# A change to a kernel

A Trainium2 kernel in Tile for eight cores. Each change is traced through the code before it is run; then its result is given, and at the end why.

## The inputs

From the reference program:

~~~python
D_MODEL = 4096
BATCH = 1
SEQ = 256
DEPTH = 1
POOL_WINDOWS = (2, 4, 8, 16)
POOL_GROUPS = 4
POOL_WIDTH = D_MODEL // 2
POOL_GROUP_DIM = POOL_WIDTH // POOL_GROUPS
HEAD_DIM = 128
N_Q_HEADS = D_MODEL // 256
N_KV_HEADS = N_Q_HEADS // 4
GQA_GROUP = N_Q_HEADS // N_KV_HEADS
NSA_WIDTH = N_Q_HEADS * HEAD_DIM
KV_WIDTH = N_KV_HEADS * HEAD_DIM
N_NSA_BRANCHES = 3
CMP_BLOCK = 32
CMP_STRIDE = 16
SLC_BLOCK = 64
SLC_TOPK = 16
WINDOW = 512
Q_BLOCK = 128
N_MERGE = 2
IN_WIDTHS = (POOL_WIDTH, POOL_WIDTH, NSA_WIDTH, NSA_WIDTH, KV_WIDTH, KV_WIDTH, KV_WIDTH, KV_WIDTH, KV_WIDTH, KV_WIDTH, N_NSA_BRANCHES * N_Q_HEADS, N_MERGE * D_MODEL)
IN_WIDTH = 2 * POOL_WIDTH + 2 * NSA_WIDTH + 6 * KV_WIDTH + N_NSA_BRANCHES * N_Q_HEADS + N_MERGE * D_MODEL
EPS = 1e-6
NEG_INF = -1e30
FORCED_SCORE = 1e6
kernel_name = 'hybrid_pool_nsa_gated_trunk'
_drawn_inputs = setup_float32
def setup_float32(seed: int = 0) -> dict:
    key = jax.random.key(0)
    ks = jax.random.split(key, 16)
    def nrm(k, shape, s):
        return jax.random.normal(k, shape, jnp.float32) * s
    return {
        'x': nrm(ks[0], (BATCH, SEQ, D_MODEL), 1.0),
        'norm_g': 1.0 + nrm(ks[1], (DEPTH, D_MODEL), 0.02),
        'w_in': nrm(ks[2], (DEPTH, D_MODEL, IN_WIDTH), D_MODEL ** -0.5),
        'merge_bias': nrm(ks[3], (DEPTH, N_MERGE, D_MODEL), 0.01),
        'pool_w': nrm(ks[4], (DEPTH, POOL_GROUPS, POOL_GROUP_DIM, POOL_GROUP_DIM), POOL_GROUP_DIM ** -0.5),
        'pool_scale': 1.0 + nrm(ks[5], (DEPTH, POOL_WIDTH), 0.1),
        'q_norm_g': 1.0 + nrm(ks[6], (DEPTH, HEAD_DIM), 0.02),
        'k_norm_g': 1.0 + nrm(ks[7], (DEPTH, N_NSA_BRANCHES, HEAD_DIM), 0.02),
        'cmp_pe': nrm(ks[8], (DEPTH, 2, CMP_BLOCK, HEAD_DIM), 0.1),
        'cmp_w1': nrm(ks[9], (DEPTH, 2, CMP_BLOCK * HEAD_DIM, HEAD_DIM), (CMP_BLOCK * HEAD_DIM) ** -0.5),
        'cmp_b1': nrm(ks[10], (DEPTH, 2, HEAD_DIM), 0.01),
        'cmp_w2': nrm(ks[11], (DEPTH, 2, HEAD_DIM, HEAD_DIM), HEAD_DIM ** -0.5),
        'w_pool_up': nrm(ks[12], (DEPTH, POOL_WIDTH, D_MODEL), POOL_WIDTH ** -0.5),
        'w_nsa_up': nrm(ks[13], (DEPTH, NSA_WIDTH, D_MODEL), NSA_WIDTH ** -0.5),
        'w_out': nrm(ks[14], (DEPTH, D_MODEL, D_MODEL), D_MODEL ** -0.5),
    }
def setup_float32(seed=0):
    import zlib
    import numpy as np
    out = dict(_drawn_inputs(seed))
    spreads = {}
    factors = {'norm_g': 6.14,
     'merge_bias': 36.201,
     'q_norm_g': 8.0,
     'k_norm_g': 8.0,
     'cmp_pe': 6.917,
     'cmp_b1': 27.772}
    for name, (base, spread) in spreads.items():
        noise = np.random.default_rng([zlib.crc32(name.encode()), seed]).standard_normal(out[name].shape)
        drawn = base * np.exp(spread * noise) if base else spread * noise
        out[name] = jnp.asarray(drawn.astype(out[name].dtype))
    for name, factor in factors.items():
        out[name] = (out[name] * factor).astype(out[name].dtype)
    return out
def setup_inputs():
    return {k: jnp.asarray(v).astype(jnp.bfloat16) for k, v in setup_float32(0).items()}
~~~

## The kernel

This version passes the check below. Parts that the changes do not touch are left out, as marked.

~~~python
from contextlib import ExitStack
import ml_dtypes
import numpy as np
from concourse import bass, mybir
F32 = mybir.dt.float32
F16 = mybir.dt.float16
ENG = mybir.EngineType
BF = mybir.dt.bfloat16
ALU = mybir.AluOpType
ACTF = mybir.ActivationFunctionType
AX = mybir.AxisListType
EPS = 1e-6
NEG = -1e30
T = 256
KT = 32
C_PU, C_PZ, C_Q, C_NZ, C_KV, C_G, C_M = 0, 2048, 4096, 6144, 8192, 11264, 11312
FA, FP = 3, 5
POOLF0 = 4 * FA * 128
def input_shard_spec():
    return {}
def const_tables():
    p = np.arange(128)[:, None]
    f = np.zeros((4, 128, 4 + 2 + 512 + 32 + 128 + 5), np.float32)
    for h in range(4):
        for j in range(4):
            f[h, :, j] = 2.0 ** (-8.0 * (4 * h + j + 1) / 16)
    f[:, :, 4] = (np.arange(128) >= 31)[None]
    f[:, :, 5] = 1.0
    for t in range(2):
        tok = t * 128 + p
        key = np.arange(256)[None]
        f[:, :, 6 + t * 256:6 + (t + 1) * 256] = np.where(key <= tok, key - tok, NEG)
        end = np.arange(15)[None] * 16 + 31
        f[:, :, 518 + t * 16:518 + t * 16 + 15] = np.where(end <= tok, end - tok, NEG)
    f[:, :, 550:678] = np.eye(128)
    for h in range(4):
        for i in range(5):
            f[h, :, 678 + i] = 1.0 if (h * 5 + i) // 4 in (1, 3) else 0.0
    ident = np.eye(128).astype(ml_dtypes.bfloat16)
    a = np.zeros((4, 128, 2, 256), np.float64)
    for g, w in enumerate((2, 4, 8, 16)):
        for t in range(256):
            lo = max(t + 1 - w, 0)
            for s in range(lo, t + 1):
                a[g, s % 128, s // 128, t] += 1.0 / (t + 1 - lo)
            a[g, t % 128, t // 128, t] -= 1.0
    return f, ident, a.reshape(4, 128, 512).astype(ml_dtypes.bfloat16)
def kernel(tc, ins, outs):
# ... lines 49 to 55 left out
    cf, cid, ca = const_tables()
    cf_d = nc.inline_tensor(cf, name="cf")
    cid_d = nc.inline_tensor(cid, name="cid")
    ca_d = nc.inline_tensor(ca, name="ca")
    with ExitStack() as es:
        P = es.enter_context(tc.sbuf_pool(name="main", bufs=1))
        xgT = P.tile([128, KT, T], BF, name="xgT")
        every = P.tile([128, 8, 4, T], BF, name="every")
        mine = P.tile([128, 4, T], BF, name="mine")
        yk = P.tile([128, 2 * 8 * FP * 128], BF, name="yk")
        yall = [yk[:, i * 5120:(i + 1) * 5120].rearrange("p (s a f) -> p s a f", s=8, a=FP) for i in range(2)]
        kvall = yk[:].bitcast(F16).rearrange("p (s u f) -> p s u f", s=8, u=5)
        kvunit = yk[:].bitcast(F16).rearrange("p (u f) -> p u f", u=40)
        late = xgT[:].rearrange("p a b -> p (a b)")
        ymine = [late[:, i * 640:(i + 1) * 640].rearrange("p (a b) -> p a b", a=FP) for i in range(2)]
        pg = late[:, 1280:2560].bitcast(F32).rearrange("p (a b) -> p a b", a=FP)
        xres = late[:, 2560:3584].rearrange("p (a b) -> p a b", a=2)
        osz = [(0, 0, 512), (1, 0, 256), (1, 256, 256)]
        oall = [v.rearrange("p (r f) -> p r f", r=8) for v in
                (late[:, 4096:8192], every[:].rearrange("p s a f -> p (s a f)")[:, 0:2048], every[:].rearrange("p s a f -> p (s a f)")[:, 2048:4096])]
        omine = [mine[:].rearrange("p a f -> p (a f)")[:, o:o + n] for o, n in ((0, 512), (512, 256), (768, 256))]
        kcall = P.tile([128, 8, 16], F16, name="kcall")
        kcmine = P.tile([128, 16], F16, name="kcmine")
        gvec = P.tile([32, 128], BF, name="gvec")
        gT = P.tile([128, 32], F32, name="gT")
        vecs = P.tile([128, 128], BF, name="vecs")
        vT = P.tile([128, 128], F32, name="vT")
        ident = P.tile([128, 128], BF, name="ident")
        identf = P.tile([128, 128], F32, name="identf")
        ss = P.tile([128, 2, 8], F32, name="ss")
        rstd = P.tile([128, 2], F32, name="rstd")
        rstd_bc = P.tile([128, T], F32, name="rstd_bc")
        mh = P.tile([128, 2, FP], F32, name="mh")
        th = P.tile([128, 2, FP, T], F16, name="th")
        mhalf = P.tile([128, 16], F32, name="mhalf")
        nc.vector.memset(mhalf[:], -0.5)
        nc.vector.memset(kcmine[:], 0.0)
        warm = P.tile([128, 512], BF, name="warm")
        nc.vector.memset(warm[:], 0.0)
        ones = P.tile([128, 1], BF, name="ones")
        nc.vector.memset(ones[:], 1.0)
        W = es.enter_context(tc.sbuf_pool(name="w", bufs=10))
        xc = []
        for i in range(2):
            xw = W.tile([128, 4096], BF, name="wt", tag="wt")
            xc += [xw[:, j * 1024:(j + 1) * 1024].rearrange("p (t c) -> p t c", t=2) for j in range(4)]
        def xload(c):
            nc.sync.dma_start(out=xc[c], in_=x[:, c * 512:(c + 1) * 512].rearrange("(t p) c -> p t c", p=128))
        nc.scalar.dma_start(out=gvec[:], in_=ins["norm_g"][0, :].rearrange("(k p) -> k p", p=128))
        nc.scalar.dma_start(out=ident[:], in_=cid_d[:, :])
        xload(0)
        xload(1)
        with tc.psum_pool(name="warmp", bufs=1) as WP:
            wps = WP.tile([128, 512], F32, name="wps")
            for i in range(9):
                nc.tensor.matmul(wps[:], lhsT=warm[:, 0:128], rhs=warm[:], start=True, stop=True)
        pid = nc.partition_id()
        h = pid // 2
        with tc.collective(replica_groups=[list(range(8))], sems=10,
                           shared_outs=[every[:], kcall[:], yk[:], xgT[:]]) as cc:
            s_kc, s_gp, s_kv = cc.sems[0:3]
            s_y = cc.sems[3:5]
            s_o = cc.sems[5:8]
            s_gn = cc.sems[8:10]
            def program(attn):
                nf = FA if attn else FP
                f0 = h * (FA * 128) if attn else h * (FP * 128) + POOLF0
                with ExitStack() as st:
                    S = st.enter_context(tc.sbuf_pool(name="arm", bufs=1))
                    TMP = st.enter_context(tc.sbuf_pool(name="tmp", bufs=2))
                    nmm = 4 if attn else 6
                    MM = st.enter_context(tc.psum_pool(name="mm", bufs=nmm))
                    MS = st.enter_context(tc.psum_pool(name="ms", bufs=8 - nmm))
                    st.enter_context(tc.manual_schedule(engines={ENG.PE, ENG.Activation, ENG.DVE, ENG.SP, ENG.Pool}))
                    def bank():
                        return MM.tile([128, 512], F32, name="mm", tag="mm")
                    def misc(dt=F32):
                        return MS.tile([128, 512 if dt == F32 else 1024], dt, name="ms", tag="ms")
                    gated = []
                    def wtile():
                        t = W.tile([128, 4096], BF, name="wt", tag="wt")
                        if gated:
                            gated[0] -= 1
                            if gated[0] < 0:
                                gated.clear()
                                nc.gpsimd.memset(t[:, 0:1], 0.0)
                        return t
                    def chunks(n, ncol):
                        m = 4096 // ncol
                        return [(k, min(m, n - k)) for k in range(0, n, m)]
                    def rows(src, r0, nk, c0, ncol):
                        return src[r0:r0 + nk * 128, bass.ds(c0, ncol)].rearrange("(k p) c -> p k c", p=128)
                    def wload(src, r0, c0, ncol, nk):
                        v = wtile()[:, :nk * ncol].rearrange("p (k c) -> p k c", k=nk)
                        nc.sync.dma_start(out=v, in_=rows(src, r0, nk, c0, ncol))
                        return v
                    def fill(gen, n):
                        for _ in range(n):
                            if next(gen, None) is None:
                                return
                    def drain(gen):
                        for _ in gen:
                            pass
# ... lines 159 to 171 left out
                    nc.gpsimd.dma_start(out=identf[:], in_=cf_d[0, :, 550:678])
                    if attn:
                        cst = S.tile([128, 683], F32, name="cst")
                        nc.gpsimd.dma_start(out=cst[:], in_=cf_d[bass.ds(h, 1), :, :].rearrange("o p c -> p (o c)"))
                    else:
                        am = S.tile([128, 2, 256], BF, name="am")
# ... lines 178 to 189 left out
                    def xtrans(c):
                        ps = misc(BF)
                        for k in range(4):
                            for t in range(2):
                                nc.tensor.transpose(ps[:, k * 256 + t * 128:k * 256 + t * 128 + 128], xc[c][:, t, k * 128:(k + 1) * 128], ident[:])
                        for k in range(4):
                            kt = c * 4 + k
                            if k % 2 == 0:
                                nc.vector.tensor_scalar(out=xgT[:, kt, :], in0=ps[:, k * 256:(k + 1) * 256], scalar1=gT[:, kt:kt + 1], scalar2=None, op0=ALU.mult)
                            else:
                                nc.scalar.activation(xgT[:, kt, :], ps[:, k * 256:(k + 1) * 256], ACTF.Copy, scale=gT[:, kt:kt + 1])
                    def xsq(c):
                        junk = TMP.tile([128, 1024], BF, name="junk", tag="ptb")
                        nc.scalar.activation(junk[:, 0:512], xc[c][:, 0, :], ACTF.Square, accum_out=ss[:, 0, c:c + 1])
                        junk2 = TMP.tile([128, 2, T], F32, name="junk2", tag="sb1")[:].rearrange("p a b -> p (a b)")
                        nc.vector.tensor_tensor_reduce(out=junk2, in0=xc[c][:, 1, :], in1=xc[c][:, 1, :], scale=1.0, scalar=0.0, op0=ALU.mult, op1=ALU.add, accum_out=ss[:, 1, c:c + 1])
                    def mm_t(acc, wk, kt, nb):
                        for i in range(nb):
                            nc.tensor.matmul(acc[i // 2][:, (i % 2) * 256:(i % 2) * 256 + 256], lhsT=wk[:, i * 128:(i + 1) * 128], rhs=xgT[:, kt, :],
                                             start=(kt == 0 and i % 2 == 0), stop=(kt == 31), skip_group_check=True)
                    def mm_tok(acc, wk, kt, ncol):
                        for t in range(2):
                            nc.tensor.matmul(acc[t][:, 0:ncol], lhsT=xgT[:, kt, t * 128:(t + 1) * 128], rhs=wk[:, 0:ncol], start=(kt == 0), stop=(kt == 31))
                    def half_of(acc, i):
                        return acc[i // 2][:, (i % 2) * 256:(i % 2) * 256 + 256]
                    acc = [misc(), misc()] if attn else [bank(), bank()]
                    xtrans(0)
                    xsq(0)
                    for c in range(8):
# ... lines 219 to 226 left out
                        for k in range(4):
                            kt = c * 4 + k
                            (mm_t if attn else mm_tok)(acc, wc[c // 2][:, kt % 8, :], kt, 4 if attn else 512)
                    def group_t(src, src_c, ncol, post, parts=None):
                        nb = ncol // 128
                        acc = [bank() for _ in range((nb + 1) // 2)]
# ... lines 233 to 244 left out
                    sz = S.tile([128, 4, T], F32, name="sz")
                    def post_z(i, ps):
                        zs = TMP.tile([128, T], F32, name="zs", tag="zs")
                        nc.vector.tensor_tensor(zs[:], ps, rstd_bc[:], op=ALU.mult)
                        tz = TMP.tile([128, T], F32, name="tz", tag="tz")
                        nc.scalar.activation(tz[:], zs[:], ACTF.Tanh, scale=0.5)
                        nc.vector.scalar_tensor_tensor(out=sz[:, i, :], in0=tz[:], scalar=1.0, in1=zs[:], op0=ALU.add, op1=ALU.mult)
                    rb = S.tile([128, 2, 128], F32, name="rb")
                    def rstd_calc():
                        s2 = S.tile([128, 2], F32, name="s2")
                        nc.vector.tensor_reduce(out=s2[:], in_=ss[:], axis=AX.X, op=ALU.add)
                        nc.vector.tensor_scalar(out=s2[:], in0=s2[:], scalar1=1.0 / 4096, scalar2=EPS, op0=ALU.mult, op1=ALU.add)
                        nc.gpsimd.tensor_tensor(rstd[:], s2[:], mhalf[:, 0:2], op=ALU.pow)
                        for t in range(2):
                            nc.vector.tensor_copy(rb[:, t, :], rstd[:, t:t + 1].broadcast_to([128, 128]))
                    def rstd_spread():
                        psr = misc()
                        for t in range(2):
                            nc.tensor.matmul(psr[:, t * 128:(t + 1) * 128], lhsT=rb[:, t, :], rhs=identf[:], start=True, stop=True)
                        nc.vector.tensor_copy(rstd_bc[:], psr[:, 0:256])
                    def mgroups():
                        for m in range(2):
                            def post_m(i, ps, m=m):
                                ms = TMP.tile([128, T], F32, name="ms_", tag="zs")
                                nc.vector.tensor_tensor(ms[:], ps, rstd_bc[:], op=ALU.mult)
                                nc.scalar.activation(th[:, m, i, :], ms[:], ACTF.Tanh, scale=0.5, bias=mh[:, m, i:i + 1])
                            yield from group_t(w_in, C_M + m * 4096 + f0, nf * 128, post_m)
                    def hidden(ckv):
                        Mt = S.tile([128, 32, 16], BF, name="Mt")
                        cv = ckv[:].rearrange("p (n l) -> p l n", l=16)
                        for hf in range(2):
                            nc.vector.tensor_tensor(Mt[:, hf * 16:(hf + 1) * 16, 0:15], cv[:, :, hf:hf + 15],
                                                    vT[:, V_PE + hf * 16:V_PE + hf * 16 + 16].rearrange("p (l o) -> p l o", o=1).broadcast_to([128, 16, 15]), op=ALU.add)
                        return Mt
                    def hidden_mm(Mt, w1):
                        psh = misc()
                        for l in range(32):
                            nc.tensor.matmul(psh[:, 0:15], lhsT=w1[:, l, :], rhs=Mt[:, l, 0:15], start=(l == 0), stop=(l == 31))
                        hs = S.tile([128, 16], F32, name="hs")
                        nc.vector.tensor_scalar(out=hs[:, 0:15], in0=psh[:, 0:15], scalar1=vT[:, V_B1 + ci:V_B1 + ci + 1], scalar2=None, op0=ALU.add)
                        ht = S.tile([128, 16], F32, name="ht")
                        nc.scalar.activation(ht[:, 0:15], hs[:, 0:15], ACTF.Tanh, scale=0.5)
                        nc.vector.tensor_scalar(out=ht[:, 0:15], in0=ht[:, 0:15], scalar1=0.5, scalar2=0.5, op0=ALU.mult, op1=ALU.add)
                        hid = S.tile([128, 16], BF, name="hid")
                        nc.vector.tensor_tensor(hid[:, 0:15], ht[:, 0:15], hs[:, 0:15], op=ALU.mult)
                        return hid
                    def w12():
                        w1 = wtile()[:].rearrange("p (l c) -> p l c", l=32)
                        nc.sync.dma_start(out=w1, in_=ins["cmp_w1"][0, ci].rearrange("(l p) c -> p l c", p=128))
                        w2 = S.tile([128, 128], BF, name="w2")
                        nc.sync.dma_start(out=w2[:], in_=ins["cmp_w2"][0, ci])
                        return w1, w2
                    kg = S.tile([128, 3], F32, name="kg")
                    if attn:
                        qh = S.tile([128, 4, T], BF, name="qh")
                        ql = S.tile([128, 4, T], BF, name="ql")
                        kv = S.tile([128, 5, T], F16, name="kv")
                        sq = kv[:, 0:4, :].bitcast(BF)
                        akv = [[bank(), bank()], [misc(), misc()]]
                        gt = S.tile([128, 2, 4, 3], F32, name="gt")
                        kvmine = S.tile([128, 5, 2, 128], F16, name="kvmine")
                        rstd_calc()
                        gw = S.tile([128, KT, 12], BF, name="gw")
                        nc.sync.dma_start(out=gw[:], in_=rows(w_in, 0, KT, h * 12 + C_G, 12))
                        wkv = []
                        for k0, nk in chunks(32, 652):
# ... lines 311 to 313 left out
                            wkv += [wv[:, k, :] for k in range(nk)]
                        def kvgroup():
                            for kt in range(KT):
                                for t in range(2):
                                    for i, (c0, n) in enumerate(((0, 384), (384, 268))):
                                        nc.tensor.matmul(akv[i][t][:, 0:n], lhsT=xgT[:, kt, t * 128:(t + 1) * 128], rhs=wkv[kt][:, c0:c0 + n], start=(kt == 0), stop=(kt == 31))
                                yield 1
                        def kvp(u, t):
                            return akv[0][t][:, u * 128:(u + 1) * 128] if u < 3 else akv[1][t][:, (u - 3) * 128:(u - 2) * 128]
                        for j in range(4):
                            a = half_of(acc, j)
                            nc.scalar.activation(sq[:, j, :], a, ACTF.Square)
                            nc.vector.tensor_copy(qh[:, j, :], a)
                            nc.vector.tensor_tensor(ql[:, j, :], a, qh[:, j, :], op=ALU.subtract)
                        kvg = kvgroup()
                        fill(kvg, 12)
                        rstd_spread()
                        nc.vector.tensor_scalar(out=kg[:], in0=vT[:, V_KG:V_KG + 3], scalar1=vT[:, V_QG:V_QG + 1], scalar2=None, op0=ALU.mult)
                        r2 = S.tile([128, 2], F32, name="r2")
                        nc.vector.tensor_tensor(r2[:], rstd[:], rstd[:], op=ALU.mult)
                        rh = S.tile([128, 2], F32, name="rh")
# ... lines 335 to 339 left out
                        cn = S.tile([128, 4, 2], F32, name="cn")
                        cq = S.tile([128, 4, 2], F32, name="cq")
                        def rms_coef(dst, ssq, tmp, n, mul):
                            nc.vector.tensor_tensor(tmp, ssq, r2[:].rearrange("p (o b) -> p o b", o=1).broadcast_to([128, n, 2]), op=ALU.mult)
                            nc.vector.tensor_scalar(out=tmp, in0=tmp, scalar1=1.0 / 128, scalar2=EPS, op0=ALU.mult, op1=ALU.add)
                            nc.gpsimd.tensor_tensor(dst, tmp, mhalf[:, 0:n * 2].rearrange("p (a b) -> p a b", b=2), op=ALU.pow)
                        rms_coef(cq[:], psn[:, 0:8].rearrange("p (a b) -> p a b", b=2), cn[:], 4, None)
                        nc.vector.tensor_tensor(cq[:], cq[:], rstd[:].rearrange("p (o b) -> p o b", o=1).broadcast_to([128, 4, 2]), op=ALU.mult)
                        nc.vector.tensor_scalar(out=cq[:], in0=cq[:], scalar1=128.0 ** -0.5, scalar2=None, op0=ALU.mult)
                        bias = S.tile([128, 4, 512], F32, name="bias")
                        bc = S.tile([128, 4, 32], F32, name="bc")
# ... lines 351 to 354 left out
                        ksq = S.tile([128, 5, 2], F32, name="ksq")
                        for t in range(2):
                            for i, n in ((0, 3), (1, 2)):
                                ksb = TMP.tile([128, 2, T], F32, name="ksb", tag="sb1")[:].rearrange("p a b -> p (a b)")[:, 0:n * 128]
# ... lines 359 to 363 left out
                        kn = S.tile([128, 5, 2], F32, name="kn")
                        ck = S.tile([128, 5, 2], F32, name="ck")
                        rms_coef(ck[:], ksq[:], kn[:], 5, None)
                        nc.vector.tensor_scalar(out=ck[:], in0=ck[:], scalar1=-1.0, scalar2=None, op0=ALU.add)
                        nc.vector.tensor_tensor(ck[:], ck[:], cst[:, 678:683].rearrange("p (a o) -> p a o", o=1).broadcast_to([128, 5, 2]), op=ALU.mult)
# ... lines 369 to 378 left out
                        w1, w2 = w12()
                        cc.wait_inc(s_kv, 8, acquire=[kvall])
                        cc.wait_inc(s_kc, 8, acquire=[kcall[:]])
                        kcT = S.tile([128, 1, 16], F16, name="kcT")
                        nc.vector.tensor_copy(kcT[:], kcall[:, bass.ds(h * 2 + 1, 1), :])
# ... lines 384 to 390 left out
                        identh = S.tile([128, 128], F16, name="identh")
                        nc.vector.tensor_copy(identh[:], ident[:])
                        def qk(ps, j, t, rhs):
                            nc.tensor.matmul(ps, lhsT=qh[:, j, t * 128:(t + 1) * 128], rhs=rhs, start=True, stop=False)
                            nc.tensor.matmul(ps, lhsT=ql[:, j, t * 128:(t + 1) * 128], rhs=rhs, start=False, stop=True)
# ... lines 396 to 404 left out
                        kT = S.tile([128, 2, T], F16, name="kT")
                        for i in range(2):
                            nc.vector.tensor_scalar(out=kT[:, i, :], in0=pkt[:, i * 256:(i + 1) * 256], scalar1=kg[:, 1 + i:2 + i], scalar2=None, op0=ALU.mult)
                        cvv = S.tile([128, T], BF, name="cvv")
                        nc.scalar.copy(cvv[:], pkt[:, 512:768])
                        sc = S.tile([128, 4, 2, 16], F32, name="sc")
# ... lines 411 to 415 left out
                        mc = S.tile([128, 8], F32, name="mc")
# ... lines 417 to 421 left out
                        def stA(j):
                            for t in range(2):
                                K = 128 * (t + 1)
                                ps = misc()
                                v = ps[:, 0:2 * K].rearrange("p (b k) -> p b k", b=2)
                                for b in range(2):
                                    qk(v[:, b, :], j, t, kT[:, b, 0:K])
                                sbs[j, t] = v
                        def stB1(j):
                            for t in range(2):
                                K = 128 * (t + 1)
                                sb = TMP.tile([128, 2, K], F32, name="sb", tag=f"sb{t}")
                                nc.vector.scalar_tensor_tensor(out=sb[:], in0=sbs[j, t], scalar=cq[:, j, t:t + 1],
                                                               in1=bias[:, j:j + 1, t * 256:t * 256 + K].broadcast_to([128, 2, K]), op0=ALU.mult, op1=ALU.add)
                                nm = TMP.tile([128, 2], F32, name="nm", tag=f"nm{t}")
                                nc.vector.tensor_reduce(out=nm[:], in_=sb[:], axis=AX.X, op=ALU.max, negate=True)
                                sums = TMP.tile([128, 2], F32, name="sums", tag=f"sums{t}")
                                for b in range(2):
                                    nc.scalar.activation(sb[:, b, :], sb[:, b, :], ACTF.Exp, bias=nm[:, b:b + 1], accum_out=sums[:, b:b + 1])
                                sbs[j, t] = (sb, sums)
                        def stB2(j):
                            for t in range(2):
                                K = 128 * (t + 1)
                                sb, sums = sbs[j, t]
                                nc.vector.reciprocal(sums[:], sums[:])
                                nc.vector.tensor_tensor(sums[:], sums[:], gt[:, t, j, 1:3], op=ALU.mult)
                                pb = TMP.tile([128, 2, K], BF, name="pb", tag=f"pb{t}")
                                for b in range(2):
                                    nc.vector.tensor_scalar(out=pb[:, b, :], in0=sb[:, b, :], scalar1=sums[:, b:b + 1], scalar2=None, op0=ALU.mult)
                                sbs[j, t] = pb
                        def stC(j):
                            pt = misc(BF)
                            for t in range(2):
                                pb = sbs[j, t]
                                for b in range(2):
                                    for kb_ in range(t + 1):
                                        o = b * 384 + (t * 128 if kb_ == 0 else 256)
                                        nc.tensor.transpose(pt[:, o:o + 128], pb[:, b, kb_ * 128:(kb_ + 1) * 128], ident[:])
                                nc.tensor.transpose(pt[0:15, 768 + t * 128:768 + (t + 1) * 128], pcb[:, j * 2 + t, 0:15], ident[:])
                            ptb = TMP.tile([128, 1024], BF, name="ptb", tag="ptb")
                            nc.scalar.copy(ptb[:, 0:768], pt[:, 0:768])
                            nc.scalar.copy(ptb[0:15, 768:1024], pt[0:15, 768:1024])
                            sbs[j] = ptb
                        def stD(j):
                            ptb = sbs[j]
                            po = misc()
                            nc.tensor.matmul(po[:, 0:256], lhsT=vc[0:15, :], rhs=ptb[0:15, 768:1024], start=True, stop=False)
                            for b in range(2):
                                nc.tensor.matmul(po[:, 0:256], lhsT=kv[:, 2 + 2 * b, 0:128], rhs=ptb[:, b * 384:b * 384 + 256], start=False, stop=False)
                                nc.tensor.matmul(po[:, 128:256], lhsT=kv[:, 2 + 2 * b, 128:256], rhs=ptb[:, b * 384 + 256:b * 384 + 384], start=False, stop=(b == 1))
                            nc.vector.scalar_tensor_tensor(out=mine[:, j, :], in0=po[:, 0:256], scalar=0.5, in1=sz[:, j, :], op0=ALU.mult, op1=ALU.mult)
# ... lines 473 to 477 left out
                        sm = S.tile([128, 8], F32, name="sm")
# ... lines 479 to 483 left out
                        pcb = S.tile([128, 8, 16], BF, name="pcb")
# ... lines 485 to 489 left out
                        for j in range(4):
                            stC(j)
                            if j == 0:
                                psc = misc()
                                nc.tensor.matmul(psc[0:15, 0:128], lhsT=hid[:, 0:15], rhs=w2[:], start=True, stop=True)
                                vc = S.tile([16, 128], BF, name="vc")
# ... lines 496 to 506 left out
                    else:
                        u = S.tile([128, 2, 512], BF, name="u")
# ... lines 509 to 513 left out
                        sch = S.tile([128, 4], F32, name="sch")
# ... lines 515 to 518 left out
                        ckk = S.tile([128, T], BF, name="ckk")
                        def post_k(i, ps):
                            nc.vector.tensor_tensor(ckk[:], ps, rstd_bc[:], op=ALU.mult)
                        drain(group_t(w_in, None, 128, post_k, parts=(h * 128 + C_KV,)))
# ... lines 523 to 530 left out
                        kcf = S.tile([16, 128], F32, name="kcf")
                        ks2 = S.tile([16, 2], F32, name="ks2")
# ... lines 533 to 535 left out
                        kcb = S.tile([16, 128], F32, name="kcb")
# ... lines 537 to 543 left out
                        pw = S.tile([128, 4, 512], BF, name="pw")
                        nc.sync.dma_start(out=pw[:], in_=ins["pool_w"][0, bass.ds(h, 1), :, :].rearrange("o (k p) c -> p (o k) c", p=128))
                        mT = S.tile([128, 4, T], BF, name="mT")
# ... lines 547 to 552 left out
                        fill(mg, 16)
                        cc.wait_inc(s_kv, 8, acquire=[kvall])
                        nc.gpsimd.tensor_copy(mine[:, 3, 0:4], kvall[:, 0::2, 0, 0])
                        for ob in range(4):
# ... lines 557 to 560 left out
                        cc.remote_dma_broadcast_einops(every[:], mine[:], remote_sem=s_gp, repeat="R p a f -> S p R a f")
                        cc.wait_inc(s_kc, 8, acquire=[kcall[:]])
                        drain(mg)
                    upw = []
# ... lines 565 to 569 left out
                    nc.sync.dma_start(out=xres, in_=x[:, bass.ds(pid * 512, 512)].rearrange("(t p) c -> p t c", p=128))
                    cc.wait_inc(s_gp, 8, acquire=[every[:, 1::2]])
                    for i in range(2):
                        cc.wait_inc(s_gn[i], 8, acquire=[every[:, 0::2, 2 * i:2 * i + 2]])
                    for half in range(2):
                        hs_ = slice(half * 128, half * 128 + 128)
                        bk = [bank() for _ in range(nf)]
                        for b in range(nf):
                            for kt in range(16):
                                nc.tensor.matmul(bk[b][:, 0:128], lhsT=upw[kt][:, b * 128:(b + 1) * 128], rhs=every[:, 2 * (kt // 4) + 1, kt % 4, hs_], start=(kt == 0), stop=(kt == 15))
                            nc.vector.scalar_tensor_tensor(out=pg[:, b, :], in0=th[:, 0, b, hs_], scalar=1.0, in1=bk[b][:, 0:128], op0=ALU.add, op1=ALU.mult)
                        for b in range(nf):
                            for kt in range(16):
                                nc.tensor.matmul(bk[b][:, 128:256], lhsT=upw[16 + kt][:, b * 128:(b + 1) * 128], rhs=every[:, 2 * (kt // 4), kt % 4, hs_], start=(kt == 0), stop=(kt == 15))
                            yt = TMP.tile([128, 128], F32, name="yt", tag="yt")
                            nc.vector.scalar_tensor_tensor(out=yt[:], in0=th[:, 1, b, hs_], scalar=1.0, in1=bk[b][:, 128:256], op0=ALU.add, op1=ALU.mult)
                            nc.vector.tensor_tensor(ymine[half][:, b, :], yt[:], pg[:, b, :], op=ALU.add)
                        cc.remote_dma_broadcast_einops(yall[half][:, :, 0:nf, :], ymine[half][:, 0:nf, :], remote_sem=s_y[half], repeat="R p a f -> S p R a f")
                        cc.wait_inc(s_y[half], 16, acquire=[yall[half]])
                    for oi, (half, c0, ncol) in enumerate(osz):
                        ps = bank()
                        for kt in range(32):
                            if kt < 4 * FA:
                                slot, b = 2 * (kt // FA), kt % FA
                            else:
                                slot, b = 2 * ((kt - 4 * FA) // FP) + 1, (kt - 4 * FA) % FP
                            nc.tensor.matmul(ps[:, 0:ncol], lhsT=yall[half][:, slot, b, :], rhs=wout[kt // 8][:, kt % 8, c0:c0 + ncol], start=(kt == 0), stop=(kt == 31))
                        nc.vector.scalar_tensor_tensor(out=omine[oi], in0=ps[:, 0:ncol], scalar=0.5, in1=xres[:, half, c0:c0 + ncol], op0=ALU.mult, op1=ALU.add)
                        cc.remote_dma_broadcast_einops(oall[oi], omine[oi], remote_sem=s_o[oi], repeat="R p f -> S p R f")
                        cc.wait_inc(s_o[oi], 16, acquire=[oall[oi]])
            with tc.If(pid % 2 == 0) as cmp:
                program(True)
            with cmp.Else():
                program(False)
        for oi, (half, c0, ncol) in enumerate(osz):
            nc.sync.dma_start(out=out[half * 128:half * 128 + 128, :].rearrange("p (r f) -> p r f", r=8)[:, :, c0:c0 + ncol], in_=oall[oi])
~~~

## The check

Each version is built for the chip and then run in the instruction-level simulator with its race detector on. The run must end, and the outputs must be finite and agree with the reference within bounds. A version can fail by a data race, a semaphore race, a deadlock, NaN or inf, wrong values, a read of memory that it has not written, or a refusal by the build. The simulator fills memory that was never written with NaN and refuses most reads of bytes that still belong to an earlier tile. Tile gives a tile its slot at its first write; tiles of one tag take their slots in the order in which the code first writes them, while other ready work may be reordered; a deadlock over slots is found when the kernel is built. The race detector takes semaphore waits and drains, with what follows from them, as order. Queue order serves between TensorE's matmuls and transposes, except in the row-tile case below; on another engine it does not order a compute instruction's write after an earlier compute instruction's read, whatever the distance. It also counts as data races, when nothing orders them, two engines on one PSUM bank and 32-partition quadrant, reads included; two matmuls from different row tiles of one tiling mode into one bank and quadrant; and two Pool instructions in which different Q7 cores both read or both write the same 16 partitions, the cores being counted from each operand's start partition. A wait on an engine's compute instruction covers its earlier compute instructions. Most reads of SBUF or PSUM bytes last written under another tensor's name are refused, padding included.

## Change 1, to the kernel above

~~~diff
--- before.py
+++ after.py
@@ -2,6 +2,7 @@
 import ml_dtypes
 import numpy as np
 from concourse import bass, mybir
+from concourse.masks import make_identity
 F32 = mybir.dt.float32
 F16 = mybir.dt.float16
 ENG = mybir.EngineType
@@ -20,7 +21,7 @@
     return {}
 def const_tables():
     p = np.arange(128)[:, None]
-    f = np.zeros((4, 128, 4 + 2 + 512 + 32 + 128 + 5), np.float32)
+    f = np.zeros((4, 128, 4 + 2 + 512 + 32 + 5), np.float32)
     for h in range(4):
         for j in range(4):
             f[h, :, j] = 2.0 ** (-8.0 * (4 * h + j + 1) / 16)
@@ -32,11 +33,9 @@
         f[:, :, 6 + t * 256:6 + (t + 1) * 256] = np.where(key <= tok, key - tok, NEG)
         end = np.arange(15)[None] * 16 + 31
         f[:, :, 518 + t * 16:518 + t * 16 + 15] = np.where(end <= tok, end - tok, NEG)
-    f[:, :, 550:678] = np.eye(128)
     for h in range(4):
         for i in range(5):
-            f[h, :, 678 + i] = 1.0 if (h * 5 + i) // 4 in (1, 3) else 0.0
-    ident = np.eye(128).astype(ml_dtypes.bfloat16)
+            f[h, :, 550 + i] = 1.0 if (h * 5 + i) // 4 in (1, 3) else 0.0
     a = np.zeros((4, 128, 2, 256), np.float64)
     for g, w in enumerate((2, 4, 8, 16)):
         for t in range(256):
@@ -44,7 +43,7 @@
             for s in range(lo, t + 1):
                 a[g, s % 128, s // 128, t] += 1.0 / (t + 1 - lo)
             a[g, t % 128, t // 128, t] -= 1.0
-    return f, ident, a.reshape(4, 128, 512).astype(ml_dtypes.bfloat16)
+    return f, a.reshape(4, 128, 512).astype(ml_dtypes.bfloat16)
 def kernel(tc, ins, outs):
     nc = tc.nc
     x = ins["x"][0]
@@ -53,9 +52,8 @@
     w_nu = ins["w_nsa_up"][0]
     w_o = ins["w_out"][0]
     out = outs[0][0]
-    cf, cid, ca = const_tables()
+    cf, ca = const_tables()
     cf_d = nc.inline_tensor(cf, name="cf")
-    cid_d = nc.inline_tensor(cid, name="cid")
     ca_d = nc.inline_tensor(ca, name="ca")
     with ExitStack() as es:
         P = es.enter_context(tc.sbuf_pool(name="main", bufs=1))
@@ -68,12 +66,12 @@
         kvunit = yk[:].bitcast(F16).rearrange("p (u f) -> p u f", u=40)
         late = xgT[:].rearrange("p a b -> p (a b)")
         ymine = [late[:, i * 640:(i + 1) * 640].rearrange("p (a b) -> p a b", a=FP) for i in range(2)]
-        pg = late[:, 1280:2560].bitcast(F32).rearrange("p (a b) -> p a b", a=FP)
-        xres = late[:, 2560:3584].rearrange("p (a b) -> p a b", a=2)
-        osz = [(0, 0, 512), (1, 0, 256), (1, 256, 256)]
+        pg = late[:, 1280:3840].bitcast(F32).rearrange("p (a b) -> p a b", a=FP)
+        xres = P.tile([128, 2, 512], BF, name="xres")
+        osz = [(0, 0, 512), (1, 0, 384), (1, 384, 128)]
         oall = [v.rearrange("p (r f) -> p r f", r=8) for v in
-                (late[:, 4096:8192], every[:].rearrange("p s a f -> p (s a f)")[:, 0:2048], every[:].rearrange("p s a f -> p (s a f)")[:, 2048:4096])]
-        omine = [mine[:].rearrange("p a f -> p (a f)")[:, o:o + n] for o, n in ((0, 512), (512, 256), (768, 256))]
+                (late[:, 4096:8192], every[:].rearrange("p s a f -> p (s a f)")[:, 0:3072], every[:].rearrange("p s a f -> p (s a f)")[:, 3072:4096])]
+        omine = [mine[:].rearrange("p a f -> p (a f)")[:, o:o + n] for o, n in ((0, 512), (512, 384), (896, 128))]
         kcall = P.tile([128, 8, 16], F16, name="kcall")
         kcmine = P.tile([128, 16], F16, name="kcmine")
         gvec = P.tile([32, 128], BF, name="gvec")
@@ -82,6 +80,8 @@
         vT = P.tile([128, 128], F32, name="vT")
         ident = P.tile([128, 128], BF, name="ident")
         identf = P.tile([128, 128], F32, name="identf")
+        identh = P.tile([128, 128], F16, name="identh")
+        warmf = P.tile([128, 1], F32, name="warmf")
         ss = P.tile([128, 2, 8], F32, name="ss")
         rstd = P.tile([128, 2], F32, name="rstd")
         rstd_bc = P.tile([128, T], F32, name="rstd_bc")
@@ -102,21 +102,24 @@
         def xload(c):
             nc.sync.dma_start(out=xc[c], in_=x[:, c * 512:(c + 1) * 512].rearrange("(t p) c -> p t c", p=128))
         nc.scalar.dma_start(out=gvec[:], in_=ins["norm_g"][0, :].rearrange("(k p) -> k p", p=128))
-        nc.scalar.dma_start(out=ident[:], in_=cid_d[:, :])
+        make_identity(nc, ident[:])
+        nc.vector.tensor_copy(identf[:], ident[:])
+        nc.vector.tensor_copy(identh[:], ident[:])
+        nc.scalar.activation(warmf[:], warm[:, 0:1], ACTF.Exp)
         xload(0)
         xload(1)
         with tc.psum_pool(name="warmp", bufs=1) as WP:
             wps = WP.tile([128, 512], F32, name="wps")
-            for i in range(9):
+            for i in range(11):
                 nc.tensor.matmul(wps[:], lhsT=warm[:, 0:128], rhs=warm[:], start=True, stop=True)
         pid = nc.partition_id()
         h = pid // 2
-        with tc.collective(replica_groups=[list(range(8))], sems=10,
+        with tc.collective(replica_groups=[list(range(8))], sems=12,
                            shared_outs=[every[:], kcall[:], yk[:], xgT[:]]) as cc:
             s_kc, s_gp, s_kv = cc.sems[0:3]
-            s_y = cc.sems[3:5]
-            s_o = cc.sems[5:8]
-            s_gn = cc.sems[8:10]
+            s_o = cc.sems[3:6]
+            s_gn = cc.sems[6:8]
+            s_y = [cc.sems[8:10], cc.sems[10:12]]
             def program(attn):
                 nf = FA if attn else FP
                 f0 = h * (FA * 128) if attn else h * (FP * 128) + POOLF0
@@ -169,9 +172,8 @@
                         nc.gpsimd.dma_start(out=vecs[r:r + n, :], in_=src)
                         r += n
                     nv = r
-                    nc.gpsimd.dma_start(out=identf[:], in_=cf_d[0, :, 550:678])
                     if attn:
-                        cst = S.tile([128, 683], F32, name="cst")
+                        cst = S.tile([128, 555], F32, name="cst")
                         nc.gpsimd.dma_start(out=cst[:], in_=cf_d[bass.ds(h, 1), :, :].rearrange("o p c -> p (o c)"))
                     else:
                         am = S.tile([128, 2, 256], BF, name="am")
@@ -215,6 +217,9 @@
                     acc = [misc(), misc()] if attn else [bank(), bank()]
                     xtrans(0)
                     xsq(0)
+                    psw = misc()
+                    for i in range(2):
+                        nc.tensor.matmul(psw[:], lhsT=warm[:, 0:128], rhs=warm[:], start=True, stop=True)
                     for c in range(8):
                         if c < 7:
                             xtrans(c + 1)
@@ -258,7 +263,7 @@
                         for t in range(2):
                             nc.vector.tensor_copy(rb[:, t, :], rstd[:, t:t + 1].broadcast_to([128, 128]))
                     def rstd_spread():
-                        psr = misc()
+                        psr = bank() if attn else misc()
                         for t in range(2):
                             nc.tensor.matmul(psr[:, t * 128:(t + 1) * 128], lhsT=rb[:, t, :], rhs=identf[:], start=True, stop=True)
                         nc.vector.tensor_copy(rstd_bc[:], psr[:, 0:256])
@@ -296,14 +301,12 @@
                         return w1, w2
                     kg = S.tile([128, 3], F32, name="kg")
                     if attn:
-                        qh = S.tile([128, 4, T], BF, name="qh")
-                        ql = S.tile([128, 4, T], BF, name="ql")
+                        qh = S.tile([128, 4, T], F16, name="qh")
                         kv = S.tile([128, 5, T], F16, name="kv")
                         sq = kv[:, 0:4, :].bitcast(BF)
                         akv = [[bank(), bank()], [misc(), misc()]]
                         gt = S.tile([128, 2, 4, 3], F32, name="gt")
                         kvmine = S.tile([128, 5, 2, 128], F16, name="kvmine")
-                        rstd_calc()
                         gw = S.tile([128, KT, 12], BF, name="gw")
                         nc.sync.dma_start(out=gw[:], in_=rows(w_in, 0, KT, h * 12 + C_G, 12))
                         wkv = []
@@ -320,14 +323,14 @@
                                 yield 1
                         def kvp(u, t):
                             return akv[0][t][:, u * 128:(u + 1) * 128] if u < 3 else akv[1][t][:, (u - 3) * 128:(u - 2) * 128]
+                        rstd_calc()
+                        kvg = kvgroup()
+                        fill(kvg, 4)
+                        rstd_spread()
                         for j in range(4):
-                            a = half_of(acc, j)
-                            nc.scalar.activation(sq[:, j, :], a, ACTF.Square)
-                            nc.vector.tensor_copy(qh[:, j, :], a)
-                            nc.vector.tensor_tensor(ql[:, j, :], a, qh[:, j, :], op=ALU.subtract)
-                        kvg = kvgroup()
-                        fill(kvg, 12)
-                        rstd_spread()
+                            nc.vector.tensor_tensor(qh[:, j, :], half_of(acc, j), rstd_bc[:], op=ALU.mult)
+                            nc.scalar.activation(sq[:, j, :], qh[:, j, :], ACTF.Square)
+                        fill(kvg, 8)
                         nc.vector.tensor_scalar(out=kg[:], in0=vT[:, V_KG:V_KG + 3], scalar1=vT[:, V_QG:V_QG + 1], scalar2=None, op0=ALU.mult)
                         r2 = S.tile([128, 2], F32, name="r2")
                         nc.vector.tensor_tensor(r2[:], rstd[:], rstd[:], op=ALU.mult)
@@ -343,8 +346,8 @@
                             nc.vector.tensor_tensor(tmp, ssq, r2[:].rearrange("p (o b) -> p o b", o=1).broadcast_to([128, n, 2]), op=ALU.mult)
                             nc.vector.tensor_scalar(out=tmp, in0=tmp, scalar1=1.0 / 128, scalar2=EPS, op0=ALU.mult, op1=ALU.add)
                             nc.gpsimd.tensor_tensor(dst, tmp, mhalf[:, 0:n * 2].rearrange("p (a b) -> p a b", b=2), op=ALU.pow)
-                        rms_coef(cq[:], psn[:, 0:8].rearrange("p (a b) -> p a b", b=2), cn[:], 4, None)
-                        nc.vector.tensor_tensor(cq[:], cq[:], rstd[:].rearrange("p (o b) -> p o b", o=1).broadcast_to([128, 4, 2]), op=ALU.mult)
+                        nc.vector.tensor_scalar(out=cn[:], in0=psn[:, 0:8].rearrange("p (a b) -> p a b", b=2), scalar1=1.0 / 128, scalar2=EPS, op0=ALU.mult, op1=ALU.add)
+                        nc.gpsimd.tensor_tensor(cq[:], cn[:], mhalf[:, 0:8].rearrange("p (a b) -> p a b", b=2), op=ALU.pow)
                         nc.vector.tensor_scalar(out=cq[:], in0=cq[:], scalar1=128.0 ** -0.5, scalar2=None, op0=ALU.mult)
                         bias = S.tile([128, 4, 512], F32, name="bias")
                         bc = S.tile([128, 4, 32], F32, name="bc")
@@ -365,7 +368,7 @@
                         ck = S.tile([128, 5, 2], F32, name="ck")
                         rms_coef(ck[:], ksq[:], kn[:], 5, None)
                         nc.vector.tensor_scalar(out=ck[:], in0=ck[:], scalar1=-1.0, scalar2=None, op0=ALU.add)
-                        nc.vector.tensor_tensor(ck[:], ck[:], cst[:, 678:683].rearrange("p (a o) -> p a o", o=1).broadcast_to([128, 5, 2]), op=ALU.mult)
+                        nc.vector.tensor_tensor(ck[:], ck[:], cst[:, 550:555].rearrange("p (a o) -> p a o", o=1).broadcast_to([128, 5, 2]), op=ALU.mult)
                         for t in range(2):
                             nc.vector.tensor_scalar(out=ck[:, :, t], in0=ck[:, :, t], scalar1=1.0, scalar2=rstd[:, t:t + 1], op0=ALU.add, op1=ALU.mult)
                         for u in range(5):
@@ -388,11 +391,8 @@
                                 nc.vector.tensor_copy(kv[:, p, :], src)
                             else:
                                 nc.scalar.copy(kv[:, p, :], src)
-                        identh = S.tile([128, 128], F16, name="identh")
-                        nc.vector.tensor_copy(identh[:], ident[:])
                         def qk(ps, j, t, rhs):
-                            nc.tensor.matmul(ps, lhsT=qh[:, j, t * 128:(t + 1) * 128], rhs=rhs, start=True, stop=False)
-                            nc.tensor.matmul(ps, lhsT=ql[:, j, t * 128:(t + 1) * 128], rhs=rhs, start=False, stop=True)
+                            nc.tensor.matmul(ps, lhsT=qh[:, j, t * 128:(t + 1) * 128], rhs=rhs, start=True, stop=True)
                         psS = misc()
                         for j in range(4):
                             for t in range(2):
@@ -447,7 +447,7 @@
                                 nc.vector.tensor_tensor(sums[:], sums[:], gt[:, t, j, 1:3], op=ALU.mult)
                                 pb = TMP.tile([128, 2, K], BF, name="pb", tag=f"pb{t}")
                                 for b in range(2):
-                                    nc.vector.tensor_scalar(out=pb[:, b, :], in0=sb[:, b, :], scalar1=sums[:, b:b + 1], scalar2=None, op0=ALU.mult)
+                                    (nc.vector if t == 0 else nc.gpsimd).tensor_scalar(out=pb[:, b, :], in0=sb[:, b, :], scalar1=sums[:, b:b + 1], scalar2=None, op0=ALU.mult)
                                 sbs[j, t] = pb
                         def stC(j):
                             pt = misc(BF)
@@ -567,36 +567,42 @@
                             v = wload(src, k0 * 128, f0, nf * 128, nk)
                             upw += [v[:, k, :] for k in range(nk)]
                     wout = [wload(w_o, kc * 1024, pid * 512, 512, 8) for kc in range(4)]
-                    nc.sync.dma_start(out=xres, in_=x[:, bass.ds(pid * 512, 512)].rearrange("(t p) c -> p t c", p=128))
+                    nc.sync.dma_start(out=xres[:], in_=x[:, bass.ds(pid * 512, 512)].rearrange("(t p) c -> p t c", p=128))
                     cc.wait_inc(s_gp, 8, acquire=[every[:, 1::2]])
                     for i in range(2):
                         cc.wait_inc(s_gn[i], 8, acquire=[every[:, 0::2, 2 * i:2 * i + 2]])
+                    bk = [bank() for _ in range(nf)]
+                    for b in range(nf):
+                        for kt in range(16):
+                            nc.tensor.matmul(bk[b][:, 0:256], lhsT=upw[kt][:, b * 128:(b + 1) * 128], rhs=every[:, 2 * (kt // 4) + 1, kt % 4, :], start=(kt == 0), stop=(kt == 15))
+                        nc.vector.scalar_tensor_tensor(out=pg[:, b, :], in0=th[:, 0, b, :], scalar=1.0, in1=bk[b][:, 0:256], op0=ALU.add, op1=ALU.mult)
+                    nsa_kt = [s * 4 + p * 2 + i for p in range(2) for s in range(4) for i in range(2)]
+                    ysp = ((0, 2), (2, 3)) if attn else ((0, 3), (3, 5))
                     for half in range(2):
                         hs_ = slice(half * 128, half * 128 + 128)
-                        bk = [bank() for _ in range(nf)]
+                        o = 256 + half * 128
                         for b in range(nf):
-                            for kt in range(16):
-                                nc.tensor.matmul(bk[b][:, 0:128], lhsT=upw[kt][:, b * 128:(b + 1) * 128], rhs=every[:, 2 * (kt // 4) + 1, kt % 4, hs_], start=(kt == 0), stop=(kt == 15))
-                            nc.vector.scalar_tensor_tensor(out=pg[:, b, :], in0=th[:, 0, b, hs_], scalar=1.0, in1=bk[b][:, 0:128], op0=ALU.add, op1=ALU.mult)
-                        for b in range(nf):
-                            for kt in range(16):
-                                nc.tensor.matmul(bk[b][:, 128:256], lhsT=upw[16 + kt][:, b * 128:(b + 1) * 128], rhs=every[:, 2 * (kt // 4), kt % 4, hs_], start=(kt == 0), stop=(kt == 15))
+                            for n, kt in enumerate(nsa_kt):
+                                nc.tensor.matmul(bk[b][:, o:o + 128], lhsT=upw[16 + kt][:, b * 128:(b + 1) * 128], rhs=every[:, 2 * (kt // 4), kt % 4, hs_], start=(n == 0), stop=(n == 15))
                             yt = TMP.tile([128, 128], F32, name="yt", tag="yt")
-                            nc.vector.scalar_tensor_tensor(out=yt[:], in0=th[:, 1, b, hs_], scalar=1.0, in1=bk[b][:, 128:256], op0=ALU.add, op1=ALU.mult)
-                            nc.vector.tensor_tensor(ymine[half][:, b, :], yt[:], pg[:, b, :], op=ALU.add)
-                        cc.remote_dma_broadcast_einops(yall[half][:, :, 0:nf, :], ymine[half][:, 0:nf, :], remote_sem=s_y[half], repeat="R p a f -> S p R a f")
-                        cc.wait_inc(s_y[half], 16, acquire=[yall[half]])
+                            nc.vector.scalar_tensor_tensor(out=yt[:], in0=th[:, 1, b, hs_], scalar=1.0, in1=bk[b][:, o:o + 128], op0=ALU.add, op1=ALU.mult)
+                            nc.vector.tensor_tensor(ymine[half][:, b, :], yt[:], pg[:, b, hs_], op=ALU.add)
+                            for i, (b0, b1) in enumerate(ysp):
+                                if b + 1 == b1:
+                                    cc.remote_dma_broadcast_einops(yall[half][:, :, b0:b1, :], ymine[half][:, b0:b1, :], remote_sem=s_y[half][i], repeat="R p a f -> S p R a f")
+                        for i in range(2):
+                            ra, rp = ((0, 2), (0, 3)) if i == 0 else ((2, 3), (3, 5))
+                            cc.wait_inc(s_y[half][i], 16, acquire=[yall[half][:, 0::2, ra[0]:ra[1]], yall[half][:, 1::2, rp[0]:rp[1]]])
+                    order = [(s, b) for s in range(8) for b in (range(2) if s % 2 == 0 else range(3))] + [(s, b) for s in range(8) for b in ((2,) if s % 2 == 0 else (3, 4))]
                     for oi, (half, c0, ncol) in enumerate(osz):
                         ps = bank()
-                        for kt in range(32):
-                            if kt < 4 * FA:
-                                slot, b = 2 * (kt // FA), kt % FA
-                            else:
-                                slot, b = 2 * ((kt - 4 * FA) // FP) + 1, (kt - 4 * FA) % FP
-                            nc.tensor.matmul(ps[:, 0:ncol], lhsT=yall[half][:, slot, b, :], rhs=wout[kt // 8][:, kt % 8, c0:c0 + ncol], start=(kt == 0), stop=(kt == 31))
+                        for n, (slot, b) in enumerate(order):
+                            kt = (slot // 2) * FA + b if slot % 2 == 0 else 4 * FA + (slot // 2) * FP + b
+                            nc.tensor.matmul(ps[:, 0:ncol], lhsT=yall[half][:, slot, b, :], rhs=wout[kt // 8][:, kt % 8, c0:c0 + ncol], start=(n == 0), stop=(n == 31))
                         nc.vector.scalar_tensor_tensor(out=omine[oi], in0=ps[:, 0:ncol], scalar=0.5, in1=xres[:, half, c0:c0 + ncol], op0=ALU.mult, op1=ALU.add)
                         cc.remote_dma_broadcast_einops(oall[oi], omine[oi], remote_sem=s_o[oi], repeat="R p f -> S p R f")
                         cc.wait_inc(s_o[oi], 16, acquire=[oall[oi]])
+                    nc.gpsimd.tensor_copy(oall[0][:, 0, 0:1], oall[0][:, 0, 0:1])
             with tc.If(pid % 2 == 0) as cmp:
                 program(True)
             with cmp.Else():
~~~

### Trace

1. The hunks in diff order.
 - `cf` shrinks to 555 columns; the ident table and `cid_d` go.
 - `pg` becomes `late[:, 1280:3840]`, `xres` its own tile; `osz`, `oall` and `omine` are resized.
 - New tiles `identh`, `warmf`; `make_identity`, two copies, an early Exp; 11 warm matmuls.
 - `sems=12`; `s_y` becomes four semaphores.
 - The `identf` DMA goes; `cst` is 555 wide. `psw` takes a `ms` slot.
 - `rstd_spread` takes a `mm` slot in the attention arm.
 - `qh` becomes F16 and is scaled by `rstd_bc`; `ql` goes; `rstd_calc` moves; `cq` is recomputed; `qk` is one matmul.
 - `stB2` sends t=1 to Pool.
 - The tail: `bk` is held over both halves, split y sends, reordered sums, a final Pool copy.

2. Constants. 4+2+512+32+5 = 555, and the flags sit at 550..554. The reader `cst[:, 550:555]` matches. `ident` is written by `make_identity` before the two DVE copies, which write `identf` and `identh` under their own names. These come before the collective, under Tile's tracking, so the transposes and `rstd_spread` read written bytes. `warm` is memset before the Exp reads it. Left-out lines that might name the old columns cannot be seen.

3. Do the views overlap? `late` has 32*256 = 8192 elements. `ymine` holds 0..1279. `pg` holds 2560 bf16, which is 1280 F32 = 5*256, in 1280..3839. `oall[0]` holds 4096..8191. They are disjoint, and `xres` has left. `oall[1]` is 3072 = 8*384 and `oall[2]` is 1024 = 8*128. `omine` ranges 0..511, 512..895 and 896..1023 fill `mine`'s 4*256 elements exactly. The column pairs (0,384) and (384,128) cover 512.

4. Space. `xres` adds 2048 bytes per partition and `identh` 256 to the main pool, plus a small tile. The attention arm loses `ql` (2048), 512 of `cst` and its own `identh`. The pool arm grows by about 2.3 KiB, and its total cannot be formed from printed lines.

5. PSUM before the q product. Attention has 4 `mm` and 4 `ms` slots. `acc` takes two `ms` only at its first matmuls, after `xtrans(0)`, `psw` and `xtrans(1)` have each taken one. `xtrans(1)` needs one: `xtrans(0)` is freed by its DVE and ACT reads, `psw` by its matmuls. In the pool arm `acc` is in `mm`, so `xtrans(0)` and `psw` fill the two `ms` slots and free in the same way. No wait is circular.

6. Can `rstd_spread` deadlock now that it precedes the reads of `acc`? After `fill(kvg, 4)`, `akv` holds two `mm` and two `ms`, and `acc` the other two `ms`. A `misc()` there would need `acc`, whose release needs `rstd_bc`. The changed line `psr = bank() if attn else misc()` takes the third `mm` slot, and two are free. PE waits for `rb`, which needs DVE and Pool work on `ss`, not later PE work. `acc` then frees for the later `misc()` calls.

7. Pool order with `rstd_calc` after the `wkv` loads. `wtile` may issue a Pool memset that waits for a `wt` slot. Six loads of up to 6 k-tiles (4096//652 = 6), with 2 x tiles and 4 weight tiles, make 12 against 10 slots. The early slots free from x and q work, none of it needing `rstd`. Where `gated` is armed is left out; the release does not depend on `rstd` for these tiles.

8. Arithmetic of q. Before, `cq` = rstd*(ssq*r2/128+EPS)^-0.5*128^-0.5 on raw q. Now q holds rstd, `sq` is its square, and `cq` = (ssq/128+EPS)^-0.5*128^-0.5. The product is the same. `r2` remains for `ck`. F16 has 11 significant bits, the precision `kT` already has, and normalised q with `norm_g` near 6 stays far below F16's maximum. Scores lose the low bf16 term, but that rounding is comparable to k's own. `qk` with start and stop clears bits, not data, so the b=0 columns survive b=1.

9. Pool in `stB2`. `sb`, `sums` and `pb` are SBUF, as the Trainium skill's PSUM page requires for GpSimd. Each operand starts at partition 0, so core k keeps its 16 partitions. Reads of DVE and ACT results cross engines and Tile waits for them, and `stC` waits for `pb` in the same way. The call is in program order ahead of `stD` and the broadcast that needs it, so Pool's queue forms no cycle.

10. The `bk` banks. Attention uses 3 of 4, the pool arm 5 of 6. Columns 0:256 hold the pool sum, 256:384 half 0, 384:512 half 1. Half 0's n=0 has `start=True`, which per the Trainium skill's PSUM page clears written bits over the bank and leaves data; the pool group is already finished. Does PE write `bk[b]` while DVE reads it for `pg`? Same tile, same bank: Tile serialises the pair. The same holds for half 1 against half 0's `yt` read. `nsa_kt` starts 0,1,4,5 and ends 14,15, with all 16 once; start at n=0, stop at n=15.

11. y semaphores. Attention sends at b=1 (0:2) and b=2 (2:3); pool at b=2 (0:3) and b=4 (3:5). Each of 8 senders raises each of four semaphores once per half and piece. Four senders satisfy `s_gp` at 8, so one send is 2 and eight give 16. The acquired regions, even slots 0:2 or 2:3 and odd slots 0:3 or 3:5, are exactly those written. No two pieces share a semaphore.

12. Can the first y piece land on a remote `kvall` still being read? A sender has waited for every `s_gp` and `s_gn`. Pool cores copy from `kvall` into `mine` before their gp send, and attention cores' outputs depend on their kv reads. Can `oall[0]` overwrite `xgT` in use? Its sender waited for both pieces of half 0 from all cores, which depend through `th` on their last `xgT` reads. `oall[1]` and `oall[2]` overwrite `every`; their senders waited for half 1's second piece from all, which follows each core's last matmul over `every`. The split does not weaken this.

13. Output sum. `order` has 4*2+4*3 = 20 then 4+8 = 12, so 32. (0,0) gives kt 0; (1,0) gives 12; the last, (7,4), gives 12+15+4 = 31. The weights match.

14. The final Pool copy reads and writes one element per partition of `oall[0]` in place, after that region's acquire. No remote writer remains for it, and the output DMA reads it under Tile order.

15. Weighing. The riskiest new accesses are the partial y landings over `kvall` and the reuse of `every`; the waits on `s_gp`, `s_gn` and both `s_y` pieces close them. The slot risk at `rstd_spread` is closed by `bank()`. What remains is precision and the unseen lines. A pass is expected.

Verdict before the run: it passes the check (chance of passing: 79 in 100).

### Result

The version passed the check.

## Why change 1 passed

A near version deadlocked:

~~~text
concourse.bass_interp.DeadlockException: Deadlock detected!
Tile wt_805 (needed by I-806, InstDMACopy from kernel.py::153) is waiting for a slot of tag 'wt' (without tag= or offset=, a tile's tag is its name) of pool 'w' (bufs=10); all of that tag's slots are held by wt_127, wt_128, wt_506, wt_509, wt_512, wt_515, wt_518, wt_521, wt_737, wt_771.
Tile ms_546 (needed by I-547, InstMatmult from kernel.py::268) is waiting for a slot of tag 'ms' (without tag= or offset=, a tile's tag is its name) of pool 'ms' (bufs=4); all of that tag's slots are held by ms_220, ms_221, ms_500, ms_501.
[cut]
~~~

From that version to this one:

~~~diff
--- before.py
+++ after.py
@@ -264,5 +264,5 @@
                             nc.vector.tensor_copy(rb[:, t, :], rstd[:, t:t + 1].broadcast_to([128, 128]))
                     def rstd_spread():
-                        psr = misc()
+                        psr = bank() if attn else misc()
                         for t in range(2):
                             nc.tensor.matmul(psr[:, t * 128:(t + 1) * 128], lhsT=rb[:, t, :], rhs=identf[:], start=True, stop=True)
~~~

The easiest place to break was the slot taken in `rstd_spread`, because the change moves its call ahead of the reads of `acc`. In the attention arm the `ms` pool has 4 slots. `acc = [misc(), misc()]` holds two, and `akv = [[bank(), bank()], [misc(), misc()]]` takes the other two once `fill(kvg, 4)` has written them.

`acc` is released only after `nc.vector.tensor_tensor(qh[:, j, :], half_of(acc, j), rstd_bc[:], op=ALU.mult)`. That needs `rstd_bc`, which `rstd_spread` computes through `psr`. The second `akv` pair lives on into the rest of `kvgroup`, which stands later in the code.

With `psr = misc()` this is a circle. The message shows it: `ms_546`, needed by matmult I-547, finds all four slots held by `ms_220`, `ms_221`, `ms_500`, `ms_501`, whose two consecutive pairs match the `misc()` pairs of `acc` and `akv`. By the hunk's line numbers, line 268 in the message is the matmul into `psr`. The `wt_805` wait is likely a consequence, since the held weight tiles include ones that the stalled matmuls still have to read.

`psr = bank() if attn else misc()` takes the third of four `mm` slots, two of which `akv[0]` holds. The version before the change read `acc` without `rstd_bc` and did so ahead of `rstd_spread`, so `misc()` was safe there. The rule, that a tile needs a free slot of its tag, comes from the message.

The trace in hindsight. The forecast was right, and step 6 decided it: its `acc`, `akv` and `rstd_bc` circle is the one the near version's message shows.

Step 7 is false in "The early slots free from x and q work": the message still lists `wt_127` and `wt_128`, likely the two `xw` tiles that both arms read, among the ten holders, beside eight later ones. Only the four q weight tiles had likely freed. The step's 12 tiles against 10 slots recounts correctly.

The pass settles, for the simulator and its detector, the doubts on precision in step 8, on y landings in step 12 and on space in step 4. Steps 2, 4 and 7 touched left-out lines. Chip behaviour: not run.

To carry over. When a change moves a tile's first write ahead of the reads that free older tiles of the same tag, count the holders at that point and check whether any holder's release needs the new tile's result.
